# A change to a kernel

A Trainium2 kernel in raw Bass. Each change is traced through the code before it is run; then its result is given, and at the end why.

## The inputs

From the reference program:

~~~python
D_MODEL = 1024
BATCH = 1
SEQ = 256
DEPTH = 2
D_CONV = D_MODEL // 2
D_POOL = D_MODEL // 2
CONV_K = 31
POOL_WINDOWS = (2, 4, 8, 16)
N_POOL_GROUPS = len(POOL_WINDOWS)
POOL_GROUP = D_POOL // N_POOL_GROUPS
POOL_OUT_GROUP = D_MODEL // N_POOL_GROUPS
N_BRANCHES = 2
D_IN = 2 * D_CONV + D_POOL + N_BRANCHES * D_MODEL
N_EXPERT_GROUPS = 4
EXPERTS_PER_GROUP = 8
N_EXPERTS = N_EXPERT_GROUPS * EXPERTS_PER_GROUP
TOP_K = 2
D_EXPERT = D_MODEL // 4
N_MOD = 6
EPS = 1e-6
HEAD_DIM = 64
DIFF_HEADS = 4
DIFF_VDIM = 2 * HEAD_DIM
SB_HEADS = 8
DIFF_WIDTH = DIFF_HEADS * DIFF_VDIM
SB_WIDTH = SB_HEADS * HEAD_DIM
MIX_WIDTH = DIFF_WIDTH + SB_WIDTH
DIFF_QK = DIFF_HEADS * 2 * HEAD_DIM
SB_QK = SB_HEADS * HEAD_DIM
IN_WIDTH = 2 * DIFF_QK + DIFF_WIDTH + 2 * SB_QK + SB_WIDTH
Q_BLOCK = 128
PEER_HEADS = 8
N_KEYS = 128
N_EXPERTS_2 = N_KEYS * N_KEYS
PEER_TOPK = 16
HALF_Q = 128
QUERY_DIM = 2 * HALF_Q
TOKEN_CHUNK = 128
DEEPNORM_ALPHA = (2.0 * DEPTH) ** 0.25
LN_EPS = 1e-5
def setup_inputs(seed=0):
    out = dict(first_inputs(seed))
    for name, value in second_inputs(seed + 1).items():
        if name != "x":
            out[name + "_2"] = value
    return out
def setup_inputs(seed=0):
    import zlib
    import numpy as np
    out = dict(_drawn_inputs(seed))
    spreads = {}
    factors = {'conv_b': 3.312,
     'conv_ln_g': 2.701,
     'conv_ln_b': 4.582,
     'b_conv_out': 3.813,
     'b_router_group': 4.485,
     'b_router_expert': 4.693,
     'subln_g_2': 5.442}
    for name, (base, spread) in spreads.items():
        noise = np.random.default_rng([zlib.crc32(name.encode()), seed]).standard_normal(out[name].shape)
        drawn = base * np.exp(spread * noise) if base else spread * noise
        out[name] = __import__('jax').numpy.asarray(drawn.astype(out[name].dtype))
    for name, factor in factors.items():
        out[name] = (out[name] * factor).astype(out[name].dtype)
    return out
~~~

## The kernel

This version passes the check below. Parts that the changes do not touch are left out, as marked.

~~~python
import math
from contextlib import ExitStack
import concourse.bass as bass
import numpy as np
from concourse import mybir
F32 = mybir.dt.float32
BF16 = mybir.dt.bfloat16
F32R = mybir.dt.float32r
U32 = mybir.dt.uint32
I32 = mybir.dt.int32
ALU = mybir.AluOpType
ACT = mybir.ActivationFunctionType
# ... lines 13 to 16 left out
L = 2
# ... lines 18 to 29 left out
PH, PTOP, NK = 8, 16, 128
# ... lines 31 to 34 left out
SLOTS = 3
# ... lines 36 to 44 left out
IN2_T, WO_T, WQ_T, KEY_T, U_T = 12, 4, 8, 1, NK // 2
QK_T = 8
VALUE_TILES = range(QK_T, IN2_T)
J_WO = IN2_T
# ... lines 49 to 54 left out
LIN2_T = IN2_T + WO_T + WQ_T
# ... lines 56 to 164 left out
def program(nc, w_ada, wstream, w_moe, x_in, params1, params2, consts, inv_count, out):
    ctx = ExitStack()
    with ctx:
# ... lines 168 to 469 left out
        def _(pe):
# ... lines 471 to 517 left out
            def half_tile(rings, c, j0, pairs, outs, closed, x_low=None, x_first=False, x_high=None):
                pe.wait_ge(hi_ready, pairs * 2 + c + 1)
# ... lines 520 to 534 left out
                if c % 2 == 0:
                    pe.wait_ge(split_ready, pairs + c // 2 + 2)
                else:
                    j = j0 + c // 2
                    pe.wait_ge(slot_free[j % SLOTS], rings + j // SLOTS + 2)
# ... lines 540 to 576 left out
            for l in range(L):
                rings = l * (TILES1 // SLOTS)
# ... lines 579 to 581 left out
                for j in range(IN_T):
                    linear(rings, J_IN + j, H, j, units, l * 2 * KC if j == 0 else None)
# ... lines 584 to 592 left out
                w = loaded(rings, J_POOL)
# ... lines 594 to 601 left out
                for j in range(CONV_T):
                    w = loaded(rings, J_CONV + j)[:, :].rearrange("p (k n) -> p k n", k=CC)
# ... lines 604 to 613 left out
                for j in range(OUT_T):
                    linear(rings, J_OUT + j, MIX, UN_OUT + j, units)
# ... lines 616 to 730 left out
                    spread(p - 2, gate_up(p))
                    turn_act(p, down(p - 1))
                spread(MOE_BLOCKS - 2)
                spread(MOE_BLOCKS - 1, down(MOE_BLOCKS - 1))
            norm_sum(2 * L, range(KC))
            with pe.Fori(0, L) as l:
                rings = l * (TILES2 // SLOTS) + L * (TILES1 // SLOTS)
                units = l * UNITS2 + BASE2
                stat0 = l * 4 + (L * 4 + 1)
                pairs = l * PAIRS2
                def split_linear(t, event=None):
                    for n in range(2):
                        first = n == 0 and event is not None
                        half_tile(rings, 2 * t + n, 0, pairs,
                                  [(lin[t % LB][:, n * T:(n + 1) * T], [whole_x(k) for k in range(KC)])], True,
                                  (x_lo_ready, event + 1) if first else None,
                                  x_high=(x_hi_ready, event * (KC // 2)) if first else None)
                def value_half(v, a):
                    bank = lin[1]
                    if a == 0:
                        if v >= 1:
                            pe.wait_ge(lin_free, units + (QK_T + v + LB))
                        mm(bank[:, :], zeros[:, :], zero_row, start=True, stop=False)
                    outs = [(bank[:, th * T:(th + 1) * T],
                             [(slice(k * T, (k + 1) * T),
                               [x_parts[:, q, 4 * a + k, th * P:(th + 1) * P] for q in range(2)])
                              for k in range(KC // 2)]) for th in range(TH)]
                    half_tile(rings, 2 * (QK_T + v) + a, 0, pairs, outs, False, x_first=True)
                    if a == 1:
                        mm(bank[:, :], zeros[:, :], zero_row, start=False, stop=True).then_inc(values_done, 1)
                pe.wait_ge(alpha_made, 1)
                for j in range(QK_T):
                    pe.wait_ge(lin_free, units + j + 1)
                    split_linear(j, l * 2 if j == 0 else None)
                def scores(d):
                    b, h = divmod(d, DH)
                    if d >= 2:
                        pe.wait_ge(smax_ready, l * 8 + d - 1)
                    for m in range(2):
                        r = slice(m * HD, (m + 1) * HD)
                        last = mm(acc[:, 2 * (d % 2) + m, 0:(b + 1) * P], DQ[r, h, b * P:(b + 1) * P],
                                  DK[r, h, 0:(b + 1) * P], start=True, stop=True)
                    last.then_inc(sc_done, 1)
                def sb_rows(hh):
                    return slice((hh % 2) * HD, (hh % 2 + 1) * HD)
                def sb_scores(hh):
                    if hh >= 2:
                        pe.wait_ge(zs_ready, l * SH + hh - 1)
                    bank, r, c = sb_bank[hh % 2], sb_rows(hh), hh // 2
                    mm(bank[:, 0:T], SKT[r, c, 0:P], SQT[r, c, :], start=True, stop=True)
                    mm(bank[:, T:SW], SKT[r, c, P:T], SQT[r, c, P:T], start=True, stop=True).then_inc(z_done, 1)
                def sb_sums(hh):
                    pe.wait_ge(sp_ready, l * (SH // 2) + (hh // 2 + 1))
                    if hh >= 2:
                        pe.wait_ge(wl_ready, l * SH + hh - 1)
                    bank = sb_bank[hh % 2]
                    mm(bank[:, 0:T], later[:, :], LS[:, hh, 0:T], start=True, stop=False)
                    mm(bank[:, P:T], ones[:, :], LS[:, hh, T:SW], start=False, stop=True)
                    mm(bank[:, T:SW], later[:, :], LS[:, hh, T:SW], start=True, stop=True).then_inc(sums_done, 1)
                def sb_values(w4):
                    for q in range(2):
                        pe.wait_ge(ww_ready, l * (SH // 2) + (2 * w4 + q + 1))
                        for hh in (4 * w4 + 2 * q, 4 * w4 + 2 * q + 1):
                            o, c = sb_bank[w4][sb_rows(hh), :], hh // 2 % 2
                            mm(o[:, c * T:(c + 1) * T], SV[:, 0, hh * HD:(hh + 1) * HD], WW[:, hh, 0:T],
                               start=True, stop=False)
                            last = mm(o[:, c * T + P:(c + 1) * T], SV[:, 1, hh * HD:(hh + 1) * HD],
# ... lines 798 to 803 stand in the diff
                def att_turn(d):
                    pe.wait_ge(att_ready, l * 8 + d + 1)
                    if d >= 1:
                        pe.wait_ge(tr_out, l * 8 + d)
                    for kb in range(d // DH + 1):
                        last = nc.tensor.transpose(lin[0][:, kb * P:(kb + 1) * P],
                                                   ATT[d % 2][:, 0, kb * P:(kb + 1) * P], ident[:, :])
                    last.then_inc(tr_done, 1)
                for d in range(8):
# ... lines 813 to 822 stand in the diff
                    o = lin[h // 2][:, h % 2 * T:(h % 2 + 1) * T]
                    mm(o, DV[:, 0, h * P:(h + 1) * P], ATT_T[:, h, 0, :], start=True, stop=False)
                    last = mm(o[:, P:T], DV[:, 1, h * P:(h + 1) * P], ATT_T[:, h, 1, P:T], start=False, stop=True)
                last.then_inc(dpv_done, 1)
                sb_sums(0)
                sb_sums(1)
                pe.wait_ge(dsq_ready, l + 1)
                for q in range(2):
                    last = mm(acc[:, q, :], ones[:, :], DSQ[:, 2 * q:2 * q + 2, :], start=True, stop=True)
                last.then_inc(dss_done, 1)
                for hh in range(2, SH):
                    sb_sums(hh)
                def residual():
                    open_acc()
                    for th in range(TH):
                        for k in range(KC):
                            mm(acc[:, 2 * th + k // 4, k % 4 * P:(k % 4 + 1) * P], xT[:, k, th * P:(th + 1) * P],
                               ALPHA_I, start=False, stop=False)
                def token_outs(parts):
                    return [(acc[:, 2 * th + half, :], [(slice(half * 512, (half + 1) * 512), parts(th))])
                            for th in range(TH) for half in range(2)]
                def ln_turn(n):
                    pe.wait_ge(near_ready, l * 2 + n + 1)
                    pe.wait_ge(far_ready, l * 2 + n + 1)
                    for j in range(4):
                        for k in (2 * j, 2 * j + 1):
                            for th in range(TH):
                                last = nc.tensor.transpose(
                                    turned_bank(j)[:, k % 2 * T + th * P:k % 2 * T + (th + 1) * P],
                                    ZN[:, th, k * P:(k + 1) * P], ident[:, :])
                        last.then_inc(ln_turned, 1)
                pe.wait_ge(dln_ready, l + 1)
                residual()
                for k in range(KC):
                    if k % 4 == 0:
                        pe.wait_ge(mixt_hi if k == 0 else mixt_split, l + 1 if k == 0 else l * 2 + 2)
                    half_tile(rings, 2 * J_WO + k, 0, pairs,
                              token_outs(lambda th: [x_parts[:, q, k, th * P:(th + 1) * P] for q in range(2)]),
                              False, (mixt_split, l * 2 + 1) if k == 0 else None, x_first=True)
                    if k == 0:
                        pe.wait_ge(wl_ready, l * SH + SH)
                        sb_values(0)
                        sb_values(1)
                close_acc(acc_done)
                ln_turn(0)
                pe.wait_ge(x_chunks, l * 8 + (KC + 2))
                for t in range(J_WQ, J_WQ + WQ_T):
                    pe.wait_ge(lin_free, units + t + 1)
                    split_linear(t, l * 2 + 1 if t == J_WQ else None)
                pe.wait_ge(lin_free, units + UN_SC + LB)
                w = loaded(rings, J_KEY)[:, :].rearrange("p (s n) -> p s n", s=HP)
                for s in range(8):
                    th, q = divmod(s, 4)
                    pe.wait_ge(lin_free, units + UN_SC + s + 1)
                    for a in range(4):
                        hp = 4 * q + a
                        last = mm(lin[(UN_SC + s) % LB][:, a * P:(a + 1) * P], QT[:, hp, th * P:(th + 1) * P],
                                  w[:, hp, :], start=True, stop=True)
                    last.then_inc(slot_free[J_KEY % SLOTS] if s == 7 else part_done, 1)
                pairs_u = pairs + LIN2_T
                def u_half(c, i):
                    out_ = lin[(UN_U + c // 2) % LB][:, c % 2 * T:(c % 2 + 1) * T]
                    half_tile(rings + i, c, J_U, pairs_u + i * SLOTS, [(out_, [whole_x(k) for k in range(KC)])], True)
                with pe.Fori(0, HEAD) as i:
                    for s in range(SLOTS):
                        pe.wait_ge(lin_free, units + i * SLOTS + (UN_U + s + 1))
                        u_half(2 * s, i)
# ... lines 890 to 913 left out
                def v_tile(j, i):
                    for a in range(2):
                        outs = token_outs(lambda th: (act_hi[a][:, th * P:(th + 1) * P],
                                                      act_lo[a][:, th * P:(th + 1) * P]))
                        half_tile(rings + i, 2 * j + a, J_V, pairs_u + i * SLOTS + U_T, outs, False,
# ... lines 919 to 926 left out
        def _(act):
# ... lines 928 to 930 left out
            def tile_through(rings, j):
                act.wait_ge(slot_free[j % SLOTS], rings + j // SLOTS + 2)
            def high_part(rings, c, j0, pairs, arena_col=None, final=None):
                j = j0 + c // 2
                number = pairs * 2
                act.wait_ge(w_loaded[j % SLOTS], (rings + j // SLOTS + 1) * 16)
                act.wait_ge(hi_used, number + c + 1)
                if c % 2 == 0:
                    act.wait_ge(split_ready, pairs + c // 2 + 1)
                else:
                    act.wait_ge(slot_free[(j - 1) % SLOTS], rings + (j - 1) // SLOTS + 2)
                last = A(w_hi[c % 2][:, :], slot[j % SLOTS][:, (c % 2) * HALF:(c % 2 + 1) * HALF], ACT.Copy)
                if arena_col is not None:
                    act.wait_ge(half_done, number + c + 1)
                    if final is not None:
                        act.wait_ge(gated, final)
                    last = A(act_hi[c % 2].unsqueeze(1), arena[:, bass.ds(arena_col, 1), :], ACT.Copy)
                last.then_inc(hi_ready, 1)
            def halves_done(number):
                act.wait_ge(half_done, number + 2)
# ... lines 951 to 1005 left out
            for l in range(L):
# ... lines 1007 to 1042 left out
                    square(2 * j)
                    act.wait_ge(lin_free, units + UN_OUT + j + 1 + LB)
                    square(2 * j + 1)
                root(l * 4 + 4, D)
                modulated(1, l * 2 * KC + KC, l * 2 + 2)
                for i, b in enumerate((0, 2, 1, 3)):
                    act.wait_ge(tok_turned, l * 2 + i // 2 + 1)
                    A(XTOK[0][:, b * 512:(b + 1) * 512], acc[:, b, :], ACT.Copy).then_inc(tok_hi, 1)
                act.wait_ge(rl_ready, l + 1)
                A(RT[:, 200:210], RT[:, 200:210], ACT.Exp).then_inc(re_ready, 1)
                for k in range(KC):
                    act.wait_ge(gathered, l * KC + k + 1)
                    A(XS[:, k, 0:2 * T], gather_bank(k), ACT.Copy).then_inc(gather_out, 1)
                act.wait_ge(attr_done, l + 1)
                A(XA[:, 0:2 * T], stat[0:AT_N, :], ACT.Copy).then_inc(attr_out, 1)
                if l + 1 < L:
                    act.dma_start(par1[:, 0:NCOL1], params1[l + 1]).then_inc(par1_loaded, 16)
                def y_high(p):
                    act.wait_ge(y_done, l * Y_PARTS + p + 1)
                    act.wait_ge(spread_ready, l * MOE_BLOCKS + p + 1)
                    act.wait_ge(spread_done, l * (MOE_BLOCKS - 1) + p)
                    if p < MOE_BLOCKS - 1:
                        A(Y_HI[:, :], duo[:, :, :].rearrange("p b n -> p (b n)"), ACT.Identity,
                          scale=slot_w[:, p % 2:p % 2 + 1]).then_inc(y_hi_ready, 1)
                    else:
                        for n in range(2):
                            act.wait_ge(y_done, l * Y_PARTS + p + 1 + n)
                            A(Y_HI[:, n * 512:(n + 1) * 512], duo[:, n, :], ACT.Identity,
                              scale=slot_w[:, p % 2:p % 2 + 1]).then_inc(y_hi_ready, 1)
                for p in range(MOE_BLOCKS):
                    act.wait_ge(gu_done, l * MOE_BLOCKS + p + 1)
                    act.wait_ge(act_ready, l * MOE_BLOCKS + p)
                    A(SILU, GATE_UP[:, 0:T], ACT.Silu).then_inc(silu_done, 1)
                    if p >= 1:
                        y_high(p - 1)
                    act.wait_ge(turned, l * MOE_BLOCKS + p + 1)
                    act.wait_ge(y_done, l * Y_PARTS + p)
                    act.wait_ge(spread_ready, l * MOE_BLOCKS + p)
                    A(BACK, TURNED[:, 0:2 * P + 4], ACT.Copy).then_inc(act_t_ready, 1)
                y_high(MOE_BLOCKS - 1)
                root_table()
                if l + 1 == L:
                    high_part(L * (TILES1 // SLOTS), 0, 0, 0)
                for n in range(KC):
                    act.wait_ge(x_added, l * ADDS1 + OUT_T + n + 1)
                    square(n)
                root(l * 4 + 5, D)
            high_part(L * (TILES1 // SLOTS), 1, 0, 0)
            for k in range(KC):
                act.wait_ge(scaled_x, L * 2 * KC + k + 1)
                last = A(x_hi[:, k, :], H[:, k], ACT.Copy)
                if k % 2 == 1:
                    last.then_inc(x_hi_ready, 1)
            for k in range(KC):
                A(xT[:, k, :], H[:, k], ACT.Copy).then_inc(x_chunks, 1)
            with act.Fori(0, L) as l:
                units = l * UNITS2 + BASE2
                rings = l * (TILES2 // SLOTS) + L * (TILES1 // SLOTS)
                pairs = l * PAIRS2
                for j in range(QK_T):
                    high_part(rings, 2 * j + 2, 0, pairs)
                    high_part(rings, 2 * j + 3, 0, pairs)
                    which, half = divmod(j, 2)
                    A((DQ, DK, SQT, SKT)[which][:, 2 * half:2 * half + 2],
                      unit2(l, j)[:, :].rearrange("p (c t) -> p c t", c=2), ACT.Copy).then_inc(lin_free, 1)
                def values_out(v):
                    act.wait_ge(values_done, l * len(VALUE_TILES) + (v + 1))
                    which, half = divmod(v, 2)
                    A((DV, SV)[which][:, :, half * T:(half + 1) * T],
                      lin[1][:, :].rearrange("p (c t) -> p c t", c=2), ACT.Copy).then_inc(lin_free, 1)
                act.wait_ge(lam_in, l + 1)
                A(lamb[:, 2:4], lamb[:, 0:2], ACT.Exp).then_inc(lam_exp, 1)
                def ln_normalized(n, name_g, name_b):
                    act.wait_ge(var_ready, l * 2 + n + 1)
                    A(LN_STD, LN_STD, ACT.Sqrt).then_inc(std_ready, 1)
                    act.wait_ge(ln_scaled, l * 2 + n + 1)
                    A(ZN[:, 1, :], acc[:, 2:4, :].rearrange("p b n -> p (b n)"), ACT.Identity,
                      scale=LN_SCALE[:, 1:2], bias=LN_SHIFT[:, 1:2]).then_inc(far_ready, 1)
                    g, b = par(par2, COL2, name_g), par(par2, COL2, name_b)
                    for k in range(KC):
                        act.wait_ge(ln_turned, l * 8 + (n * 4 + k // 2 + 1))
                        last = A(xT[:, k, :], turned_bank(k // 2)[:, k % 2 * T:(k % 2 + 1) * T], ACT.Identity,
                                 scale=g[:, k:k + 1], bias=b[:, k:k + 1])
                        if k % 2 == 1:
                            last.then_inc(x_chunks, 1)
                        elif n == 0:
                            last.then_inc(lin_free, 1)
                def soft(d):
                    b = d // DH
                    act.wait_ge(smax_ready, l * 8 + d + 1)
                    for m in range(2):
                        last = A(EXO[d % 2][:, m, 0:(b + 1) * P], SCO[d % 2][:, m, 0:(b + 1) * P], ACT.Exp,
                                 bias=rsm[:, 4 * (d % 2) + m:4 * (d % 2) + m + 1],
                                 accum_out=rsm[:, 4 * (d % 2) + 2 + m:4 * (d % 2) + 3 + m])
                    last.then_inc(e_ready, 1)
                def move(d):
                    b, h = divmod(d, DH)
                    act.wait_ge(tr_done, l * 8 + d + 1)
                    A(ATT_T[:, h, 0:b + 1, b * P:(b + 1) * P],
                      lin[0][:, 0:(b + 1) * P].rearrange("p (k q) -> p k q", k=b + 1),
                      ACT.Copy).then_inc(tr_out, 1)
                def sb_decay(hh):
                    act.wait_ge(zs_ready, l * SH + hh + 1)
                    A(LS[:, hh], ZS[:, hh], ACT.Abs)
                    act.drain()
                    A(LS[:, hh], LS[:, hh], ACT.Exp, scale=-1.0)
                def sb_log(q):
                    pair = slice(2 * q, 2 * q + 2)
                    A(LS[:, pair], LS[:, pair], ACT.Ln, bias=1.0).then_inc(l1_ready, 1)
                def sb_weights(q):
# ... lines 1153 to 1169 stand in the diff
                sb_log(1)
                act.wait_ge(dpv_done, l + 1)
                for q in range(2):
                    last = A(DSQ[:, 2 * q:2 * q + 2], lin[q][:, :].rearrange("p (c t) -> p c t", c=2), ACT.Square)
                last.then_inc(dsq_ready, 1)
                sb_log(2)
                sb_log(3)
                act.wait_ge(dss_done, l + 1)
                A(DRS, accT[:, 0:4, :], ACT.Ln, scale=1.0 / (2 * HD), bias=EPS_COL).then_inc(dln_ready, 1)
                act.drain()
                A(DRS, DRS, ACT.Exp, scale=-0.5).then_inc(drs_ready, 1)
                for q in range(4):
                    sb_weights(q)
                for w4 in range(2):
                    act.wait_ge(spv_done, l * 2 + w4 + 1)
                    A(x_hi[:, 4 + 2 * w4:6 + 2 * w4], sb_bank[w4][:, :].rearrange("p (c t) -> p c t", c=2),
                      ACT.Copy).then_inc(spv_hi, 1)
                for c in range(2 * J_WO + 1, 2 * J_WQ + 2):
                    high_part(rings, c, 0, pairs)
                ln_normalized(0, "ln1_g", "ln1_b")
                for j in range(WQ_T):
                    if j < WQ_T - 1:
                        high_part(rings, 2 * (J_WQ + j) + 2, 0, pairs)
                        high_part(rings, 2 * (J_WQ + j) + 3, 0, pairs)
                    else:
                        high_part(rings, 0, J_U, pairs + LIN2_T)
                    A(QT[:, 2 * j:2 * j + 2], unit2(l, UN_WQ + j)[:, :].rearrange("p (c t) -> p c t", c=2),
                      ACT.Copy).then_inc(lin_free, 1)
                for s in range(8):
                    th, q = divmod(s, 4)
                    A(SC[th][:, 4 * q:4 * q + 4, :],
                      unit2(l, UN_SC + s)[:, :].rearrange("p (a n) -> p a n", a=4),
                      ACT.Copy).then_inc(lin_free, 1)
                pairs = l * PAIRS2 + LIN2_T
                def gelu(j, i):
                    halves_done(pairs * 2 + i * 6 + (2 * j + 2))
                    A(arena[:, bass.ds(i * 6 + 2 * j, 2), :],
                      lin[(UN_U + j) % LB][:, :].rearrange("p (c t) -> p c t", c=2), ACT.Gelu).then_inc(lin_free, 1)
                def u_steps(i):
                    for s in range(SLOTS):
                        high_part(rings + i, 2 * s + 1, J_U, pairs + i * 3)
                        high_part(rings + i, 2 * s + 2, J_U, pairs + i * 3)
                        gelu(s, i)
                def gelu_table():
                    A(lamb[:, 10:11], ones[:, 0:1], ACT.Gelu)
                gelu_table()
                with act.Fori(0, HEAD - 1) as i:
                    u_steps(i)
                act.wait_ge(bl_ready, l + 1)
                A(BE, BE, ACT.Exp).then_inc(be_ready, 1)
                gelu_table()
                with act.Fori(HEAD - 1, HEAD) as i:
                    u_steps(i)
                act.wait_ge(ptr_done, l + 1)
                A(slotsT, acc[:, 2, :].rearrange("p (q t) -> p q t", q=2), ACT.Copy)
                A(gatesT, acc[:, 3, 0:T], ACT.Copy).then_inc(ptr_out, 1)
                def gelu_parts(t):
                    done = tokens_gated(t)
                    bank = lin[(UN_U + t) % LB][:, :].rearrange("p (c t) -> p c t", c=2)
                    halves_done(pairs * 2 + 2 * t + 2)
                    if done > 0:
                        last = A(bank[:, :, 0:done], bank[:, :, 0:done], ACT.Gelu)
                    if done < T:
                        last = A(arena[:, 2 * t:2 * t + 2, done:T], bank[:, :, done:T], ACT.Gelu)
                    last.then_inc(gelu_ready, 1)
                def scale_group(g):
                    act.wait_ge(hot_ready, l * G4 + (g + 1))
# ... lines 1237 to 1240 left out
                for c in range(C_TAIL, 2 * U_T):
                    if c + 1 < 2 * U_T:
                        high_part(rings, c + 1, J_U, pairs)
# ... lines 1244 to 1248 left out
                with act.Fori(0, U_T // SLOTS) as i:
                    for c in range(2 * SLOTS):
                        high_part(rings + i, c, J_V, pairs + i * 3 + U_T, i * 6 + c, l + 1 if c == 0 else None)
                for c in range(U_T // SLOTS * 6, 2 * U_T):
                    high_part(rings, c, J_V, pairs + U_T, c)
                for c in range(2):
                    high_part(rings + TILES2 // SLOTS, c, 0, pairs + 2 * U_T)
# ... lines 1256 to 1260 left out
        def _(dve):
# ... lines 1262 to 1278 left out
            def low_part(c, j, number, arena_col=None):
                dve.wait_ge(hi_ready, number + c + 1)
                if arena_col is not None:
                    TT(act_lo[c % 2].unsqueeze(1), arena[:, bass.ds(arena_col, 1), :], act_hi[c % 2].bitcast(F32).unsqueeze(1),
                       ALU.subtract).then_inc(act_lo_ready, 1)
                dve.wait_ge(half_done, number + c + 1)
                TT(w_lo[c % 2][:, :], slot[j % SLOTS][:, (c % 2) * HALF:(c % 2 + 1) * HALF], w_hi[c % 2][:, :].bitcast(F32),
                   ALU.subtract).then_inc(slot_free[j % SLOTS] if c % 2 else split_ready, 1)
# ... lines 1287 to 1294 left out
            for l in range(L):
# ... lines 1296 to 1457 left out
                place, number = RT2[:, 644:676], RT2[:, 676:708]
# ... lines 1459 to 1496 left out
                V.tensor_copy(number, table[:, EXPERT_AT:EXPERT_AT + NE])
# ... lines 1498 to 1518 left out
                for c, block in enumerate(BLOCKS):
                    for rank, _, rows in windows_of(c):
                        V.tensor_copy(expect[rows, c:c + 1], number[rows, rank:rank + 1])
# ... lines 1522 to 1560 left out
                    if p >= 1:
                        y_low(p - 1)
                    dve.wait_ge(act_t_ready, l * MOE_BLOCKS + p + 1)
                    if p >= 2:
                        dve.wait_ge(spread_done, l * (MOE_BLOCKS - 1) + p - 1)
                    STT(slot_w[:, p % 2:p % 2 + 1], SLOT_AT[:, AT_EXPERT:AT_EXPERT + 1], expect[:, p:p + 1],
                        SLOT_AT[:, AT_WEIGHT:AT_WEIGHT + 1], ALU.is_equal, ALU.mult)
                    TS(SPREAD[p % 2], iota[:, 0:T], SLOT_AT[:, AT_TOKEN:AT_TOKEN + 1], None, ALU.is_equal)
                    dve.drain().then_inc(spread_ready, 1)
                y_low(MOE_BLOCKS - 1)
                if l + 1 < L:
                    dve.wait_ge(par1_loaded, (l + 1) * 16 + 16)
                    modulation(l + 1, 0, 2 * KC, 0, "norm_g", ADA_GROUPS * (l + 1) + 1)
                else:
                    TS(ALPHA_I, ident[:, :], ALPHA, None, ALU.mult)
                    TT(later[:, :], later[:, :], ident[:, :], ALU.add)
                    V.memset(EPS_COL, EPS2)
                    dve.drain().then_inc(alpha_made, 1)
                for n in range(KC):
                    if n % 2 == 0:
                        dve.wait_ge(moe_done, l * 4 + n // 2 + 1)
                    STT(xT[:, n], accT[:, n, :], mod[:, 5 * KC + n:5 * KC + n + 1], xT[:, n],
                        ALU.mult, ALU.add).then_inc(x_added, 1)
                if l + 1 == L:
                    low_part(0, 0, 0)
                dve.drain().then_inc(layer_end1, 1)
            rstd(L * 3 + 1)
            fg = par(cst, COLC, "final_g")
            for k in range(KC):
                STT(H[:, k], xT[:, k], fg[:, k:k + 1], RSTD[:, 0], ALU.mult, ALU.mult).then_inc(scaled_x, 1)
            for k in range(KC):
                dve.wait_ge(x_hi_ready, k // 2 + 1)
                last = TT(x_lo[:, k, :], H[:, k], x_hi[:, k, :].bitcast(F32), ALU.subtract)
            last.then_inc(x_lo_ready, 1)
            dve.drain().then_inc(layer_end2, 1)
            def ln_statistics(done, root_value):
                dve.wait_ge(acc_done, done)
                for b in range(4):
                    V.bn_stats(LN_STATS[:, b, :], acc[:, b, :])
                dve.drain()
                for th in range(TH):
                    V.bn_aggr(LN_MV[:, th, :], LN_STATS[:, 2 * th:2 * th + 2, :].rearrange("p b n -> p (b n)"))
                dve.drain()
                TS(LN_STD, LN_MV[:, :, 1], EPS2, None, ALU.add).then_inc(var_ready, 1)
                dve.wait_ge(std_ready, root_value)
                V.reciprocal(LN_SCALE, LN_STD)
                dve.drain()
                STT(LN_SHIFT, LN_MV[:, :, 0], -1.0, LN_SCALE, ALU.mult, ALU.mult)
                dve.drain().then_inc(ln_scaled, 1)
                TS(ZN[:, 0, :], acc[:, 0:2, :].rearrange("p b n -> p (b n)"), LN_SCALE[:, 0:1], LN_SHIFT[:, 0:1],
                   ALU.mult, ALU.add).then_inc(near_ready, 1)
            def ln_split(done):
                def low(j):
                    c = slice(2 * j, 2 * j + 2)
                    return TT(x_lo[:, c, :], xT[:, c, :], x_hi[:, c, :].bitcast(F32), ALU.subtract)
                for j in range(4):
                    c = slice(2 * j, 2 * j + 2)
                    dve.wait_ge(x_chunks, done + (KC + j + 1))
                    V.tensor_copy(x_hi[:, c, :], xT[:, c, :]).then_inc(x_hi_ready, 1)
                    dve.drain()
                    if j >= 1:
                        low(j - 1)
                return low(3)
            with dve.Fori(0, L) as l:
                units = l * UNITS2 + BASE2
                stat0 = l * 4 + (L * 4 + 1)
                root0 = l * 2 + (L * 3 + 1)
# ... lines 1628 to 1634 stand in the diff
                TT(LAM_PRODUCTS, lq, par(par2, COL2, "lam_k"), ALU.mult)
                dve.drain()
                V.tensor_reduce(lamb[:, 0:2], LAM_PRODUCTS.rearrange("p (q n) -> p q n", q=2), AX.X, ALU.add)\
                    .then_inc(lam_in, 1)
                dve.wait_ge(lam_exp, l + 1)
                TT(lamb[:, 4:5], lamb[:, 3:4], lamb[:, 2:3], ALU.subtract)
                dve.drain()
                TT(lamb[:, 5:6], lamb[:, 4:5], par(par2, COL2, "lambda_init"), ALU.subtract)
                TT(DIFF_GAIN, par(par2, COL2, "subln_g"), par(par2, COL2, "keep"), ALU.mult)
                dve.drain()
                dve.wait_ge(alibi_made, l + 1)
                def shifted(d):
                    b, h = divmod(d, DH)
                    kv = (b + 1) * P
                    s = SCO[d % 2]
                    dve.wait_ge(sc_done, l * 8 + d + 1)
                    STT(s[:, :, 0:kv], acc[:, 2 * (d % 2):2 * (d % 2) + 2, 0:kv], HD ** -0.5,
                        ALIBI[:, h, b, 0:kv].unsqueeze(1).to_broadcast([P, 2, kv]), ALU.mult, ALU.add)
                    dve.drain()
                    a = 4 * (d % 2)
                    V.tensor_reduce(rsm[:, a:a + 2], s[:, :, 0:kv], AX.X, ALU.max)
                    dve.drain()
                    TS(rsm[:, a:a + 2], rsm[:, a:a + 2], -1.0, None, ALU.mult).then_inc(smax_ready, 1)
                def combined(d):
                    b, h = divmod(d, DH)
                    kv = (b + 1) * P
                    a = 4 * (d % 2)
                    dve.wait_ge(e_ready, l * 8 + d + 1)
                    V.reciprocal(rsm[:, a + 2:a + 4], rsm[:, a + 2:a + 4])
                    dve.drain()
                    TT(rsm[:, a + 3:a + 4], rsm[:, a + 3:a + 4], lamb[:, 5:6], ALU.mult)
                    TS(EXO[d % 2][:, 0, 0:kv], EXO[d % 2][:, 0, 0:kv], rsm[:, a + 2:a + 3], None, ALU.mult)
                    dve.drain()
                    if d >= 2:
                        dve.wait_ge(tr_done, l * 8 + d - 1)
                    STT(ATT[d % 2][:, 0, 0:kv], EXO[d % 2][:, 1, 0:kv], rsm[:, a + 3:a + 4],
                        EXO[d % 2][:, 0, 0:kv], ALU.mult, ALU.add).then_inc(att_ready, 1)
                def sb_scaled(hh):
                    dve.wait_ge(z_done, l * SH + hh + 1)
                    STT(ZS[:, hh], sb_bank[hh % 2][:, 0:SW], HD ** -0.5, MASKED, ALU.mult, ALU.add).then_inc(zs_ready, 1)
                def sb_softplus(q):
                    pair = slice(2 * q, 2 * q + 2)
                    dve.wait_ge(l1_ready, l * (SH // 2) + (q + 1))
                    STT(LS[:, pair], ZS[:, pair], 0.0, LS[:, pair], ALU.max, ALU.add).then_inc(sp_ready, 1)
                def sb_exponents(q):
                    for hh in (2 * q, 2 * q + 1):
                        dve.wait_ge(sums_done, l * SH + hh + 1)
                        TT(WW[:, hh], ZS[:, hh], sb_bank[hh % 2][:, 0:SW], ALU.subtract).then_inc(wl_ready, 1)
                for d in range(8):
                    shifted(d)
# ... lines 1685 to 1691 stand in the diff
                sb_softplus(1)
                sb_exponents(0)
                sb_softplus(2)
                sb_exponents(1)
                sb_softplus(3)
                sb_exponents(2)
                sb_exponents(3)
                dve.wait_ge(drs_ready, l + 1)
                for q in range(2):
                    STT(MIXT[:, 2 * q:2 * q + 2], lin[q][:, :].rearrange("p (c t) -> p c t", c=2), DIFF_GAIN,
                        DRS[:, 2 * q:2 * q + 2], ALU.mult, ALU.mult)
                dve.drain()
                V.tensor_copy(x_hi[:, 0:4, :], MIXT[:, 0:4]).then_inc(mixt_hi, 1)
                dve.drain()
                TT(x_lo[:, 0:4, :], MIXT[:, 0:4], x_hi[:, 0:4, :].bitcast(F32), ALU.subtract).then_inc(mixt_split, 1)
                for w4 in range(2):
                    dve.wait_ge(spv_hi, l * 2 + w4 + 1)
                    c = slice(4 + 2 * w4, 6 + 2 * w4)
                    last = TT(x_lo[:, c, :], sb_bank[w4][:, :].rearrange("p (c t) -> p c t", c=2),
                              x_hi[:, c, :].bitcast(F32), ALU.subtract)
                last.then_inc(mixt_split, 1)
                for c in range(2 * J_WO + 1, 2 * J_WQ + 2):
                    low_part(c, c // 2, number)
                ln_statistics(l * 2 + 1, root0 + 1)
                ln_split(l * 8).then_inc(x_lo_ready, 1)
                for c in range(2 * J_WQ + 2, 2 * LIN2_T):
                    low_part(c, c // 2, number)
                number = l * (2 * PAIRS2) + 2 * LIN2_T
                def top16(vals, work, n, step, topv, topi):
                    for s in range(n):
                        V.max(topv[:, s, 0:8], vals[:, s, :])
                        if s % step == step - 1:
                            yield
                    dve.drain()
                    for s in range(n):
                        V.max_index(topi[:, s, 0:8], topv[:, s, 0:8], vals[:, s, :])
                        V.match_replace(work[:, s, :], topv[:, s, 0:8], vals[:, s, :], -3.0e38)
                        if s % (step // 2) == step // 2 - 1:
                            yield
                    dve.drain()
                    for s in range(n):
                        V.max(topv[:, s, 8:16], work[:, s, :])
                        if s % step == step - 1:
                            yield
                    dve.drain()
                    for s in range(n):
                        V.max_index(topi[:, s, 8:16], topv[:, s, 8:16], work[:, s, :])
                        if s % step == step - 1:
                            yield
                    dve.drain()
                def routing():
                    for th in range(TH):
                        yield from top16(SC[th], WORK, HP, 4, TOPV, TOPI)
                        V.tensor_copy(TOPF.rearrange("p h q j -> p (h q) j"), TOPI)
                        tv = TOPV.rearrange("p (h q) j -> p h q j", q=2)
                        for h in range(PH):
                            TT(CAND[:, h, :].rearrange("p (a b) -> p a b", a=16),
                               tv[:, h, 0, :].unsqueeze(2).to_broadcast([P, 16, 16]),
                               tv[:, h, 1, :].unsqueeze(1).to_broadcast([P, 16, 16]), ALU.add)
                            if h % 2 == 1:
                                yield
                        dve.drain()
                        yield from top16(CAND, CWORK, PH, 2, BV, BPH)
                        TT(BE[:, th], BV, BV[:, :, 0:1].to_broadcast([P, PH, PTOP]), ALU.subtract)
                        TS(BA, BP, 4, None, ALU.logical_shift_right)
                        TS(BB, BP, 15, None, ALU.bitwise_and)
                        dve.drain()
# ... lines 1759 to 1784 left out
                for c in range(HEAD_C):
                    low_part(c, J_U + c // 2, number)
# ... lines 1787 to 1800 left out
                low_part(HEAD_C, J_U + HEAD_C // 2, number)
# ... lines 1802 to 1823 left out
                for c in range(C_TAIL, 2 * U_T + 2):
                    if c < 2 * U_T:
                        low_part(c, J_U + c // 2, number)
# ... lines 1827 to 1838 left out
                with dve.Fori(0, U_T // SLOTS) as i:
                    for c in range(2 * SLOTS):
                        low_part(c, J_V + c // 2, number + i * 6 + 2 * U_T, i * 6 + c)
                for c in range(U_T // SLOTS * 6, 2 * U_T):
                    low_part(c, J_V + c // 2, number + 2 * U_T, c)
                low_part(0, 0, number + 4 * U_T)
# ... lines 1845 to 1921 left out
~~~

## The check

Each version is built for the chip and then run in the instruction-level simulator with its race detector on. The run must end, and the outputs must be finite and agree with the reference within bounds. A version can fail by a data race, a semaphore race, a deadlock, NaN or inf, wrong values, a read of memory that it has not written, or a refusal by the build. The simulator fills memory that was never written with NaN and refuses most reads of bytes that still belong to an earlier tile.

## Change 1, to the kernel above

~~~diff
--- before.py
+++ after.py
@@ -798,6 +798,9 @@
                                       WW[:, hh, T:SW], start=False, stop=True)
                     last.then_inc(spv_done, 1)
                 pe.wait_ge(lin_free, units + QK_T + LB)
+                for v in range(len(VALUE_TILES)):
+                    value_half(v, 0)
+                    value_half(v, 1)
                 for d in range(2):
                     scores(d)
                     sb_scores(d)
@@ -813,10 +816,7 @@
                     if d + 2 < 8:
                         scores(d + 2)
                         sb_scores(d + 2)
-                    value_half(d // 2, d % 2)
-                    if d >= 1:
-                        att_turn(d - 1)
-                att_turn(7)
+                    att_turn(d)
                 pe.wait_ge(tr_out, l * 8 + 8)
                 pe.wait_ge(lin_free, units + IN2_T + LB)
                 for h in range(DH):
@@ -1153,17 +1153,15 @@
                     pair = slice(2 * q, 2 * q + 2)
                     act.wait_ge(wl_ready, l * SH + (2 * q + 2))
                     A(WW[:, pair], WW[:, pair], ACT.Exp).then_inc(ww_ready, 1)
+                for v in range(len(VALUE_TILES)):
+                    for c in range(2 * (QK_T + v) + 2, min(2 * (QK_T + v) + 4, 2 * IN2_T + 1)):
+                        high_part(rings, c, 0, pairs)
+                    values_out(v)
                 for d in range(8):
-                    if d >= 2 and d % 2 == 0:
-                        values_out(d // 2 - 1)
                     soft(d)
                     sb_decay(d)
-                    if d >= 2:
-                        move(d - 2)
-                    if d + 1 < 8:
-                        high_part(rings, 2 * QK_T + d + 2, 0, pairs)
-                values_out(3)
-                move(6)
+                    if d >= 1:
+                        move(d - 1)
                 act.drain()
                 sb_log(0)
                 move(7)
@@ -1628,7 +1626,7 @@
                 def moved2(u):
                     dve.wait_ge(lin_free, units + u + 1 + LB)
                 number = l * (2 * PAIRS2)
-                for c in range(1, 2 * QK_T + 1):
+                for c in range(1, 2 * IN2_T + 1):
                     low_part(c, c // 2, number)
                 dve.wait_ge(par2_loaded, l * 16 + 16)
                 lq = par(par2, COL2, "lam_q")
@@ -1685,7 +1683,6 @@
                     sb_scaled(d)
                     if d >= 1:
                         combined(d - 1)
-                    low_part(2 * QK_T + 1 + d, QK_T + (d + 1) // 2, number)
                 combined(7)
                 dve.drain()
                 sb_softplus(0)
~~~

### Trace

1. The hunks, in order.
   - PE, before the heads: all four value tiles (`value_half(v, 0)`, `value_half(v, 1)`) now run ahead of `scores(0)`. This touches bank `lin[1]`, `hi_ready`, `split_ready`, `slot_free`, `lin_free`, `values_done`.
   - PE, head loop: `value_half(d // 2, d % 2)` goes; `att_turn(d)` replaces `att_turn(d - 1)` and the trailing `att_turn(7)`. This touches `lin[0]`, `att_ready`, `tr_out`, `tr_done`.
   - ACT: a new loop runs `high_part` for the value tiles together with `values_out(v)` before the heads. In the head loop `move(d - 1)` replaces `move(d - 2)`; the per-head `high_part`, `values_out(3)` and `move(6)` go.
   - DVE, top of the layer: the `low_part` loop grows from `range(1, 2 * QK_T + 1)` to `range(1, 2 * IN2_T + 1)`.
   - DVE, head loop: `low_part(2 * QK_T + 1 + d, ...)` goes.

2. Coverage of the weight halves. `QK_T` is 8 and `IN2_T` is 12, so `VALUE_TILES` has 4 members.
   - PE: tile v uses c = 2 * (8 + v) + a, so c = 16..23, each once.
   - ACT: v=0 gives range(18, 20); v=1 gives 20, 21; v=2 gives 22, 23; v=3 gives range(24, min(26, 25)), which is 24. The old head loop gave 16 + d + 2 for d = 0..6, also 18..24. The next block starts at `2 * J_WO + 1` = 25, so no half is missed or repeated.
   - DVE: old 1..16 plus 17..24 from the heads; new 1..24. The same set, and the next loop also starts at 25.

3. Bank `lin[1]` between value tiles. For v=1, PE waits `lin_free >= units + (8 + 1 + LB)`. The eight QK copies bring the count to units + QK_T + LB, as the wait `units + QK_T + LB` requires, and `values_out(0)` supplies the next one. The bank is therefore drained before the zeroing matmul that opens the next tile, and `values_out(v)` waits `values_done` at v + 1. The count fits.

4. `att_turn(d)` against `move`. `att_turn(d)` waits `att_ready >= l * 8 + d + 1` and, for d >= 1, `tr_out >= l * 8 + d`, which means moves 0..d-1 are done. ACT now runs `move(d - 1)` in trip d and `move(7)` after `sb_log(0)`, so moves 0..7 each occur once. Does trip d close a loop?
   - `att_ready` for d comes from `combined(d)`, which DVE runs in its trip d + 1, after `shifted(d + 1)` and `sb_scaled(d + 1)`.
   - Those need `scores(d + 1)` and `sb_scores(d + 1)`. PE issued them in trip d - 1, or before the loop for d = 0.
   - `combined(d)` needs `e_ready` from `soft(d)`, which ACT runs in its trip d, before `move(d)` in trip d + 1.
   - `move(d - 1)` in ACT trip d needs `tr_done` from `att_turn(d - 1)`, whose inputs are already met.
   No cycle shows among the printed lines of the head loop. Lines 813 to 815's waits are unchanged where printed.

5. The larger DVE loop against its suppliers. `low_part` opens with `dve.wait_ge(hi_ready, number + c + 1)`. For l = 0 `number` is 0, so c = 18 waits for `hi_ready >= 19`. Who supplies the nineteenth increment? `hi_ready` rises by one per `high_part`.
   - c = 0: at the end of the first half, `high_part(L * (TILES1 // SLOTS), 0, 0, 0)`.
   - c = 1: `high_part(L * (TILES1 // SLOTS), 1, 0, 0)`.
   - QK loop: 2j + 2 and 2j + 3 for j = 0..7, c = 2..17.
   The total is 18. The nineteenth is `high_part(18)`, now in the new ACT loop at v = 0.

6. What stands on the ACT queue between c = 17 and c = 18? The body order is the QK loop, `def values_out`, then `act.wait_ge(lam_in, l + 1)` and `A(lamb[:, 2:4], lamb[:, 0:2], ACT.Exp)`, then the definitions, then the new value loop. The `lam_in` wait is at loop-body level, not inside a function, so it is issued before `high_part(18)`. Each engine has its own instruction stream, and the Trainium skill's architecture page says engines synchronize only through semaphores; the printed ACT queue has no way past a wait that is not met.

7. Who raises `lam_in`? On DVE the order is: the `low_part` loop, `dve.wait_ge(par2_loaded, ...)`, the `LAM_PRODUCTS` multiply, a drain, and `V.tensor_reduce(lamb[:, 0:2], ...)` with `.then_inc(lam_in, 1)`. That increment now follows c = 1..24 instead of c = 1..16. In the old order c = 16 needed only `hi_ready >= 17`, available from the QK loop, so DVE reached the reduction and released ACT. In the new order, for l = 0:
   - DVE finishes c = 1..17. For c = 17 it needs `half_done >= 18`; PE can run `value_half(0, 0)` and `value_half(0, 1)` without any value copy, so this passes, given that the omitted part of `half_tile` signals as before.
   - DVE reaches c = 18 and waits for `hi_ready >= 19`.
   - ACT finishes its eight QK copies, with `hi_ready` at 18, and waits for `lam_in >= 1`.
   - `lam_in` rises only after DVE's loop ends.

8. Could the other queues break this? PE goes on to `value_half(1, 0)`, where it waits for the `lin_free` increment from `values_out(0)`, behind ACT's `lam_in` wait. No PE instruction shown raises `hi_ready` or `lam_in`. DMA refills raise `w_loaded`, a different semaphore. Could `lam_in` already stand at 1? The first trip of the `Fori` needs l + 1 = 1, and the printed increment is once per layer, after the loop. Left-out lines that might touch it are not visible; the printed pairing of one increment to one wait per layer leaves nothing spare.

9. Remaining places. The `zeros` and `zero_row` operands, `w_hi[c % 2]` and the destination slices of DV and SV keep their names and shapes, so no new operand form appears. Moving `values_out` earlier only brings forward the first writes of DV and SV in the layer. In layer 1 their overwrite would come after the previous layer's readers on PE, because PE issues the new value halves after them. That point is not reached.

10. Weighing. The halves and semaphore totals agree, and the head loop has no cycle of its own. The order of the first waits does not work: DVE needs ACT's c = 18 before it computes the lambda sums, and ACT needs the lambda sums before c = 18. This holds on every schedule, in the first trip of the second model's layers, before any value tile is evacuated. No earlier unordered access appears, since all operations up to that point keep their waits. The forecast is that ACT, DVE and PE stop, waiting on `lam_in`, `hi_ready` and `lin_free`.

Verdict before the run: it deadlocks (chance of passing: 3 in 100).

### Result

The version deadlocked.

~~~text
DeadlockException: Deadlock detected!
simulate(): machine quiescent with 8 timeline(s) still parked — deadlock:
  Core 0: DVE waits for ACT, ACT waits for DVE.
  The program has branches, so an instruction said to be still to come may never run.
  Core 0: DVE is stuck at I-17869 (EventSemaphore, just before kernel.py:1283): hi_ready (Sem106) is 18 and must be >= 19. ACT I-12624 (Activation, kernel.py:942) adds 1 on each pass of its loop, and ACT is stuck in that loop at I-12776; 117 more instructions would add to it.
  Core 0: ACT is stuck at I-12776 (Activation, kernel.py:1114): lam_in (Sem212) is 0 and must be >= 1. DVE I-17908 (TensorReduce, kernel.py:1635) would add 1, but comes 23 instructions after I-17869, where DVE is stuck.
  Core 0: SP is stuck at I-20380 (FusedRegOps, just before kernel.py:384): slot_free0 (Sem103) is 18 and must be >= 19. PE I-9272 (Matmult, kernel.py:879) would add 1, but comes 899 instructions after I-8152, where PE is stuck; 30 more instructions would add to it.
  Core 0: PL is stuck at I-20384 (FusedRegOps, just before kernel.py:448): layer_end2 (Sem208) is 1 and must be >= 2. DVE I-19975 (Drain, just after kernel.py:1613) would add 1, but comes 1437 instructions after I-17869, where DVE is stuck.
  Core 0: PE is stuck at I-8152 (Matmult, kernel.py:753): lin_free (Sem140) is 65 and must be >= 66. ACT I-12638 (Activation, kernel.py:1106) adds 1 on each pass of its loop, and ACT is stuck 
~~~

## Trying a fix

Steps 5 to 7 found it: DVE stands at c = 18 (hi_ready is 18, needs 19) ahead of its TensorReduce, while ACT waits at lam_in >= 1 ahead of high_part(18). The repair must run the lambda sums between c = 16 and c = 18 on DVE.

~~~diff
--- before.py
+++ after.py
@@ -1627,5 +1627,5 @@
                     dve.wait_ge(lin_free, units + u + 1 + LB)
                 number = l * (2 * PAIRS2)
-                for c in range(1, 2 * IN2_T + 1):
+                for c in range(1, 2 * QK_T + 1):
                     low_part(c, c // 2, number)
                 dve.wait_ge(par2_loaded, l * 16 + 16)
@@ -1642,4 +1642,6 @@
                 dve.drain()
                 dve.wait_ge(alibi_made, l + 1)
+                for c in range(2 * QK_T + 1, 2 * IN2_T + 1):
+                    low_part(c, c // 2, number)
                 def shifted(d):
                     b, h = divmod(d, DH)
~~~

DVE now needs only hi_ready 17 before lam_in, which the QK loop supplies; c = 17 to 24 follow the lambda work and still precede the heads. The halves stay 1 to 24, each once. Half 24 should need only half 22 finished, since half_done likely starts two ahead. The main risks are that offset and an early write of DV or SV over storage shared in left-out lines; waiting for alibi_made first lessens the second. Chance of passing: 86 in 100.

The patched version passed the check.

The pass confirms that the wait circle is gone and that the check finds no other fault in the patched version, which was not run on a chip. The patch cures the fault. It gives up the change's single DVE loop: c = 17 to 24 wait for `lam_exp` and `alibi_made`. "The repair must run the lambda sums between c = 16 and c = 18" is false: by the printed waits, ACT's value loop could precede its `lam_in` wait instead.

## Why change 1 failed

Two in-order queues may not each wait for an increment that only the other can supply, and that stands behind the other's own wait. Before the change the DVE loop ended at c = 16, and the later `low_part` calls sat in the head loop, after `lam_in`. A chip would hang too: the Trainium skill's architecture page gives each engine its own stream, synchronized only through semaphores.

The trace in hindsight. The forecast was right; steps 5 to 7 decided it. Step 8's PE wait is confirmed: `lin_free` 65 against 66 is units + QK_T + LB against one more. That holds for any LB.

Step 7 rested on the left-out body of `half_tile` for `half_done`; DVE reaching the wait for `hi_ready` 19 shows that the wait for `half_done` 18 passed. Its reason is likely off: `halves_done` waits for `number + 2`, so `half_done` appears to run two ahead of the halves, and 18 is reached by c = 15, the last QK half, without the value halves. Step 4's head loop was never completed by the failing run; the patched version keeps the same head loop and passed, which bears out that it has no cycle of its own.

To carry over. When a loop of waits on one engine is lengthened ahead of an increment that another engine awaits, count the increments the other engine issues before that wait, and check that they cover the last trip of the longer loop.
